# A change to a kernel

A Trainium2 kernel in Tile for eight cores. Each change is traced through the code before it is run; then its result is given, and at the end why.

## The inputs

From the reference program:

~~~python
D_MODEL = 2048
BATCH = 1
SEQ = 256
DEPTH = 2
HEAD_DIM = 128
BLOCK = 128
A_HEADS = D_MODEL // (2 * HEAD_DIM)
DILATED_GROUPS = ((128, 1), (512, 4), (2048, 16))
B_HEADS = D_MODEL // (2 * HEAD_DIM)
MLA_Q_LORA = 512
MLA_KV_LORA = 256
MLA_NOPE = 128
MLA_ROPE = 64
MLA_V = 128
C_HEADS = D_MODEL // HEAD_DIM
PEER_HEADS = 8
PEER_N_KEYS = 128
PEER_N_EXPERTS = PEER_N_KEYS * PEER_N_KEYS
PEER_TOPK = 16
PEER_QUERY_DIM = 256
PEER_HALF = PEER_QUERY_DIM // 2
PEER_CHUNK = 128
ROPE_THETA = 10000.0
LN_EPS = 1e-5
RMS_EPS = 1e-6
NEG_INF = -1e30
DN_ALPHA = (2 * DEPTH) ** 0.25
DN_BETA = (8 * DEPTH) ** -0.25
N_EVEN = (DEPTH + 1) // 2
N_ODD = DEPTH // 2
A_QKV = 3 * A_HEADS * HEAD_DIM
EVEN_IN = A_QKV + MLA_Q_LORA + MLA_KV_LORA + MLA_ROPE
EVEN_MIX = A_HEADS * HEAD_DIM + B_HEADS * MLA_V
ODD_IN = 3 * C_HEADS * HEAD_DIM
ODD_MIX = C_HEADS * HEAD_DIM
kernel_name = "hybrid_dilated_mla_stickbreak_peer_deepnorm"
_drawn_inputs = setup_float32
def setup_float32(seed: int = 0) -> dict:
    key = jax.random.key(0)
    ks = jax.random.split(key, 16)
    f32 = jnp.float32
    def nrm(k, shape, scale):
        return jax.random.normal(k, shape, f32) * scale
    return {
        "x": nrm(ks[0], (BATCH, SEQ, D_MODEL), 1.0),
        "a_w_in": nrm(ks[1], (N_EVEN, D_MODEL, EVEN_IN), D_MODEL ** -0.5),
        "b_q_norm": 1.0 + nrm(ks[2], (N_EVEN, MLA_Q_LORA), 0.01),
        "b_w_q_b": nrm(ks[3], (N_EVEN, MLA_Q_LORA, B_HEADS * (MLA_NOPE + MLA_ROPE)), MLA_Q_LORA ** -0.5),
        "b_kv_norm": 1.0 + nrm(ks[4], (N_EVEN, MLA_KV_LORA), 0.01),
        "b_w_kv_b": nrm(ks[5], (N_EVEN, MLA_KV_LORA, B_HEADS * (MLA_NOPE + MLA_V)), MLA_KV_LORA ** -0.5),
        "ab_w_out": nrm(ks[6], (N_EVEN, EVEN_MIX, D_MODEL), DN_BETA * EVEN_MIX ** -0.5),
        "c_w_in": nrm(ks[7], (N_ODD, D_MODEL, ODD_IN), D_MODEL ** -0.5),
        "c_w_out": nrm(ks[8], (N_ODD, ODD_MIX, D_MODEL), DN_BETA * ODD_MIX ** -0.5),
        "peer_w_query": nrm(ks[9], (DEPTH, D_MODEL, PEER_HEADS * PEER_QUERY_DIM), D_MODEL ** -0.5),
        "peer_sub_keys": nrm(ks[10], (DEPTH, PEER_HEADS, 2, PEER_N_KEYS, PEER_HALF), PEER_HALF ** -0.5),
        "peer_u": nrm(ks[11], (DEPTH, PEER_N_EXPERTS, D_MODEL), D_MODEL ** -0.5),
        "peer_v": nrm(ks[12], (DEPTH, PEER_N_EXPERTS, D_MODEL), DN_BETA),
        "ln_gain": 1.0 + nrm(ks[13], (DEPTH, 2, D_MODEL), 0.01),
        "ln_bias": nrm(ks[14], (DEPTH, 2, D_MODEL), 0.01),
    }
def setup_float32(seed=0):
    import zlib
    import numpy as np
    out = dict(_drawn_inputs(seed))
    spreads = {}
    factors = {'b_q_norm': 5.438, 'b_kv_norm': 4.971}
    for name, (base, spread) in spreads.items():
        noise = np.random.default_rng([zlib.crc32(name.encode()), seed]).standard_normal(out[name].shape)
        drawn = base * np.exp(spread * noise) if base else spread * noise
        out[name] = __import__('jax').numpy.asarray(drawn.astype(out[name].dtype))
    for name, factor in factors.items():
        out[name] = (out[name] * factor).astype(out[name].dtype)
    return out
def setup_inputs():
    return {k: jnp.asarray(v).astype(jnp.bfloat16) for k, v in setup_float32(0).items()}
~~~

## The kernel

This version passes the check below. Parts that the changes do not touch are left out, as marked.

~~~python
import math
from contextlib import ExitStack
import numpy as np
import ml_dtypes
import concourse.bass as bass
from concourse import mybir
BF = mybir.dt.bfloat16
HF = mybir.dt.float16
F32 = mybir.dt.float32
U32 = mybir.dt.uint32
AF = mybir.ActivationFunctionType
OP = mybir.AluOpType
AX = mybir.AxisListType
ALPHA = 4.0 ** 0.25
LN_EPS = 1e-5
RMS_EPS = 1e-6
NEG = -1e30
GROUPS = [list(range(8))]
CORES = ("core_a", "core_b", "hbm")
def input_shard_spec():
    return {
        "b_w_q_b": (None, None, CORES),
        "b_w_kv_b": (None, None, CORES),
        "c_w_out": (None, CORES, None),
        "peer_w_query": (None, None, CORES),
        "peer_sub_keys": (None, CORES, None, None, None),
        "peer_u": (None, CORES, None),
        "peer_v": (None, CORES, None),
    }
def _constants():
    t = np.arange(256)
    def tables(half):
        inv = 10000.0 ** (-np.arange(half, dtype=np.float64) / half)
        ang = (t[:, None].astype(np.float32) * inv[None, :].astype(np.float32)).astype(np.float64)
        return np.cos(ang), np.sin(ang)
    def by_chunk(a):
        return a.reshape(2, 128, -1).transpose(1, 0, 2).reshape(128, -1)
# ... lines 38 to 58 left out
LP=[None]
class Weave:
    def __init__(self):
        self.now = self.dve = self.act = self.dma = 0.0
        self.flags = {}
        self.chains = []
    def add(self, gen, prio):
        self.chains.append([prio, 0.0, None, gen])
        self.chains.sort(key=lambda c: c[0])
    def mark(self, name, after=0.0):
        print("MARK %-10s now %.1f dve %.1f act %.1f -> %.1f" % (name, self.now+8.7, self.dve+8.7, self.act+8.7, max(self.now,self.dve,self.act)+after+8.7))
        self.flags[name] = max(self.now, self.dve, self.act) + after
    def mark_at(self, name, t):
        self.flags[name] = t
    def load(self, name, cost):
        self.dma = max(self.dma, self.now) + cost
        self.flags[name] = self.dma + 2.0
    def sent(self, name, pe=0.0, dve=0.0, act=0.0, cost=1.5, after=0.0):
        t = self.now + pe
        for e, d in ((self.dve, dve), (self.act, act)):
            if d:
                t = max(e, t) + d
        self.flags["s_" + name] = t
        self.dma = max(self.dma, t + 0.4) + cost
        self.flags[name] = self.dma + 1.7 + after + (1.0 if "begun" in self.flags else 0.0)
        print("MARK SENT_%-10s now %.1f sent %.1f dma %.1f -> %.1f" % (name, self.now+8.7, t+8.7, self.dma+8.7, self.flags[name]+8.7))
    def _due(self, c):
        t = c[1]
        for n in c[2] or ():
            if isinstance(n, float):
                t = max(t, n)
                continue
            if n not in self.flags:
                return None
            t = max(t, self.flags[n])
        return t
    def run(self):
        while self.chains:
            due = [(self._due(c), c) for c in self.chains]
            ready = [c for t, c in due if t is not None and t <= self.now]
            if not ready:
                ts = [t for t, c in due if t is not None]
                assert ts, [c[2] for c in self.chains]
                self.now = min(ts)
                continue
            c = ready[0]
# ... lines 105 to 109 left out
            if isinstance(r, tuple):
                c[1], c[2] = self.now, r
                continue
            if r.get("pe"): print("PECE", LP[0], "%.2f" % (self.now + r.get("pe") + 8.7), "%.2f" % r.get("pe"), c[0], c[3].__name__)
            pe, dve, act, lat = (r.get(k, 0.0) for k in ("pe", "dve", "act", "lat"))
            self.now += pe
            self.dve, self.act = max(self.dve, self.now), max(self.act, self.now)
            t = self.now
            if dve:
                self.dve = max(self.dve, self.now) + dve
                t = self.dve
            if act:
                self.act = max(self.act, t) + act
                t = max(t, self.act)
            c[1], c[2] = (t if r.get("wait", True) else self.now) + lat, None
def kernel(tc, ins, outs):
    nc = tc.nc
# ... lines 127 to 129 left out
    id_d = nc.inline_tensor(const["id"], name="own_id")
    lat_d = nc.inline_tensor(const["lat"], name="own_lat")
    dil_d = nc.inline_tensor(const["dil"], name="own_dil")
    late_d = nc.inline_tensor(const["late"], name="own_late")
    CH = range(2)
    M = 0.0665
    U = dict
    W = Weave()
    dep = mybir.DependencyInfo(mybir.DependencyClass.Sync, mybir.DependencyReason.DATA)
    with ExitStack() as es:
        cp = es.enter_context(tc.sbuf_pool(name="cp", bufs=1))
        xp = es.enter_context(tc.sbuf_pool(name="xp", bufs=1))
        utp = es.enter_context(tc.sbuf_pool(name="utp", bufs=16))
        stp = es.enter_context(tc.sbuf_pool(name="stp", bufs=10))
        usp = es.enter_context(tc.sbuf_pool(name="usp", bufs=3))
        bigp = es.enter_context(tc.sbuf_pool(name="bigp", bufs=4))
        pp = es.enter_context(tc.sbuf_pool(name="pp", bufs=1))
        lp = es.enter_context(tc.sbuf_pool(name="lp", bufs=1))
        w0_cm = tc.sbuf_pool(name="w0", bufs=1)
        w0 = w0_cm.__enter__()
        wp = None
        ps_t = es.enter_context(tc.psum_pool(name="ps_t", bufs=3))
        ps_m = es.enter_context(tc.psum_pool(name="ps_m", bufs=3))
        ps_s = es.enter_context(tc.psum_pool(name="ps_s", bufs=2))
        x_f = [xp.tile([128, 1024], F32, name=f"x_f{c}") for c in CH]
        ff = [xp.tile([128, 8, 256], HF, name=f"ff{c}") for c in CH]
        pr = [xp.tile([16, 8, 48], HF, name=f"pr{c}") for c in CH]
        gr = [xp.tile([128, 8, 256], HF, name=f"gr{c}") for c in CH]
        lat_f = [x_f[c][:, 0:832] for c in CH]
        x_all = [x_f[c][:].bitcast(HF).rearrange("p (r k t) -> p k r t", r=8, t=16) for c in CH]
        es.enter_context(tc.manual_schedule())
        last_pe = [None]
        def mm(o_, l_, r_, first, last):
            last_pe[0] = nc.tensor.matmul(o_, l_, r_, start=first, stop=last)
            LP[0] = last_pe[0].ins.name
            return last_pe[0]
        def mmx(o_, l_, c, k, first, last):
            mm(o_.rearrange("p (r t) -> p r t", t=16), l_, x_all[c][:, k], first, last)
        a_w = ins["a_w_in"]
        idb_t = cp.tile([128, 128], BF, name="idb_t")
# ... lines 170 to 172 left out
        def load_x(c):
            t_ = bigp.tile([128, 2048], BF, name="x_nat", tag="big")
            nc.sync.dma_start(out=t_[:], in_=ins["x"][0, c * 128 : (c + 1) * 128, :])
            x_nat.append(t_)
        load_x(0)
        w_lat = utp.tile([128, 16, 104], BF, name="w_lat", tag="ut")
# ... lines 179 to 184 left out
        def load_wa(s, after=None):
            t_ = utp.tile([128, 16, 128], BF, name="w_a", tag="ut")
            d = nc.sync.dma_start(
                out=t_[:],
                in_=a_w[0, :, bass.ds(pid * 128 + 1024 * s, 128)].rearrange("(k p) n -> p k n", p=128),
            )
            w_a.append(t_)
            if after is not None:
                tc.add_manual_dep(d.ins, after.ins.name, dep, reason="the latents go first")
            W.load(f"wa{s}", 2.9)
# ... lines 195 to 197 left out
        W.dma = 7.1
        cl, cd, ct = (cp.tile([128, const[n].shape[1]], F32, name="c_" + n) for n in ("lat", "dil", "late"))
        gains = w0.tile([6, 128], BF, name="gains")
        nc.gpsimd.dma_start(out=gains[0:4, :], in_=ins["b_q_norm"][0].rearrange("(c p) -> c p", p=128))
        nc.gpsimd.dma_start(out=gains[4:6, :], in_=ins["b_kv_norm"][0].rearrange("(c p) -> c p", p=128))
        ln_raw = w0.tile([128, 128], BF, name="ln_raw")
        nc.gpsimd.dma_start(out=ln_raw[0:64, :], in_=ins["ln_gain"].rearrange("l s (k p) -> (l s k) p", p=128))
        nc.gpsimd.dma_start(out=ln_raw[64:128, :], in_=ins["ln_bias"].rearrange("l s (k p) -> (l s k) p", p=128))
        wq_raw = w0.tile([128, 4, 192], BF, name="wq_raw")
        wkv_raw = w0.tile([128, 2, 256], BF, name="wkv_raw")
        x_own = usp.tile([128, 2048], BF, name="x_own", tag="uraw")
        cos_m, sin_m = (cl[:, i * 64 : i * 64 + 64].rearrange("p (c i) -> p c i", c=2) for i in range(2))
        idf = cl[:, 128:256]
        idh = cl[:, 256:320].bitcast(HF)
        mask_b = cl[:, 320:576].bitcast(BF).rearrange("p (c k) -> p c k", c=2)
        cos_a, sin_a = (cd[:, i * 128 : i * 128 + 128].rearrange("p (c i) -> p c i", c=2) for i in range(2))
        mask_a = cd[:, 256:768].rearrange("p (c k) -> p c k", c=2)
        tri, ones, inv = ct[:, 0:128], ct[:, 128:256], ct[:, 256:384]
        iota4 = ct[:, 384:640].bitcast(HF).rearrange("p (n f) -> p n f", f=4)
        mask_c = ct[:, 640:896].bitcast(BF).rearrange("p (c k) -> p c k", c=2)
        half = cp.tile([128, 16], F32, name="half")
        nc.vector.memset(half[:], -0.5)
        pm_inv = cp.tile([128, 2], F32, name="pm_inv")
        nc.vector.memset(pm_inv[:, 0:1], 1.0 / 2048)
        nc.vector.memset(pm_inv[:, 1:2], -1.0 / 2048)
        euler = cp.tile([128, 16], F32, name="euler")
        nc.vector.memset(euler[:], math.e)
        cat = [pp.tile([128, 2, 128], HF, name=f"cat{c}") for c in CH]
        gT = cp.tile([128, 6], F32, name="gT")
        lnp = cp.tile([128, 2, 2, 2, 16], F32, name="lnp")
        lat = [w0.tile([128, 104], F32, name=f"lat{c}") for c in CH]
        wqb = utp.tile([128, 4, 192], F32, name="wqb", tag="ut")
        wkvb = utp.tile([128, 2, 256], F32, name="wkvb", tag="ut")
        qkT = w0.tile([128, 2, 256], HF, name="qkT")
        va = w0.tile([128, 2, 128], HF, name="va")
        rs = w0.tile([128, 2, 4], F32, name="rs")
        vb = w0.tile([128, 2, 128], HF, name="vb")
        mT = w0.tile([128, 2, 256], F32, name="mT")
        mR = w0.tile([64, 2, 256], F32, name="mR")
        slots = iter(range(99))
        all_recv = [b[c][:] for c in CH for b in (x_f, ff, pr, gr)]
        cc = es.enter_context(tc.collective(replica_groups=GROUPS, shared_outs=all_recv, sems=29))
        def send(dst, src, **pattern):
            sem = cc.sems[next(slots)]
            n = cc.remote_dma_broadcast_einops(dst, src, remote_sem=sem, **pattern)
            cc.wait_inc(sem, n, acquire=[dst])
        warm = cp.tile([128, 128], BF, name="warm")
        nc.vector.memset(warm[:], 0.0)
        xT = [None, None]
        xn = [None, None]
        hold = {}
        def start():
            for c in CH:
                yield (f"x{c}",)
                xT[c] = bigp.tile([128, 16, 128], BF, name="xT", tag="big")
                for g in range(2):
                    tp = ps_t.tile([128, 8, 128], BF, name="tp", tag="tp")
                    for i in range(8):
                        k = g * 8 + i
                        nc.tensor.transpose(tp[:, i, :], x_nat[c][:, k * 128 : (k + 1) * 128], idb)
                    eng = nc.vector.tensor_copy if g == 0 else nc.scalar.copy
                    eng(out=xT[c][:, g * 8 : g * 8 + 8, :], in_=tp[:])
                yield U(pe=1.2, lat=0.8)
                yield ("wlat",)
                pl = ps_m.tile([128, 104], F32, name="pl", tag="mm")
                for k in range(16):
                    mm(pl[:], xT[c][:, k, :], w_lat[:, k, :], k == 0, k == 15)
                hold[c] = nc.vector.tensor_copy(out=lat[c][:], in_=pl[:])
                send(lat_f[c].rearrange("p (r f) -> p r f", r=8), lat[c][:], repeat="R p f -> S p R f")
                W.sent(f"lat{c}", pe=1.0, dve=0.2, cost=1.2)
                W.mark(f"xT{c}")
                W.mark(f"held{c}")
                yield U(pe=1.0)
            yield ("sm0",)
            tpp = ps_t.tile([128, 256], BF, name="tpp", tag="tp")
            nc.tensor.transpose(tpp[:, 0:6], gains[:, :], idb[0:6, 0:6])
            nc.tensor.transpose(tpp[:, 128:256], ln_raw[:, :], idb)
            nc.vector.tensor_copy(out=gT[:], in_=tpp[:, 0:6])
            nc.vector.tensor_copy(out=lnp[:].rearrange("p a l s k -> p (a l s k)"), in_=tpp[:, 128:256])
            for c in range(4):
                if c < 2:
                    nc.vector.tensor_scalar(wqb[:, c, :], wq_raw[:, c, :], gT[:, c : c + 1], None, OP.mult)
                else:
                    nc.scalar.activation(wqb[:, c, :], wq_raw[:, c, :], AF.Copy, scale=gT[:, c : c + 1])
            for c in range(2):
                nc.scalar.activation(wkvb[:, c, :], wkv_raw[:, c, :], AF.Copy, scale=gT[:, 4 + c : 5 + c])
            W.mark("wqb", 1.0)
            yield U(pe=0.2, dve=0.7, act=1.0)
        def own_x():
            yield ("xo",)
            tpo = ps_t.tile([128, 16, 32], BF, name="tpo", tag="tp")
            for k in range(16):
                nc.tensor.transpose(tpo[:, k, :], x_own[0:32, k * 128 : (k + 1) * 128], idb[0:32, 0:32])
            for c in CH:
                xn[c] = pp.tile([128, 16, 16], F32, name="xn", tag="xn", bufs=4)
                nc.vector.tensor_copy(out=xn[c][:], in_=tpo[:, :, c * 16 : c * 16 + 16])
            W.mark("xn")
            yield U(pe=0.5, dve=0.7)
        def softmax_av(c, z, mask, scale, v_b, dst, z_pe):
            w = 128 * (c + 1)
            s_ = w0.tile([128, 256], F32, name="s_", tag="s_", bufs=2)
            nc.vector.scalar_tensor_tensor(s_[:, :w], z, scale, mask[:, c, :w], OP.mult, OP.add)
            st = w0.tile([128, 4], F32, name="st", tag="sst", bufs=4)
            nc.vector.tensor_reduce(st[:, 1:2], s_[:, :w], axis=AX.X, op=OP.max, negate=True)
            nc.scalar.activation(s_[:, :w], s_[:, :w], AF.Exp, bias=st[:, 1:2], scale=1.0, accum_out=st[:, 2:3])
            yield U(pe=z_pe, dve=0.55 + 0.2 * c, act=0.3 + 0.1 * c, lat=0.15)
            nc.vector.reciprocal(st[:, 3:4], st[:, 2:3])
            pb = w0.tile([128, 256], HF, name="pb", tag="pb", bufs=2)
            nc.vector.tensor_scalar(pb[:, :w], s_[:, :w], st[:, 3:4], None, OP.mult)
            yield U(dve=0.4, lat=0.1)
            tp_ = ps_t.tile([128, 2, 128], HF, name="tpa", tag="tp")
            pT = w0.tile([128, 2, 128], HF, name="pT", tag="pT", bufs=2)
            for kt in range(c + 1):
                nc.tensor.transpose(tp_[:, kt, :], pb[:, kt * 128 : (kt + 1) * 128], idh)
            nc.vector.tensor_copy(out=pT[:, : c + 1], in_=tp_[:, : c + 1])
            yield U(pe=0.1, dve=0.2, lat=0.2)
            po = ps_s.tile([128, 128], F32, name="po", tag="sm")
            for kt in range(c + 1):
                mm(po[:], v_b[:, kt, :], pT[:, kt, :], kt == 0, kt == c)
            nc.scalar.copy(out=dst, in_=po[:])
            yield U(pe=0.1, act=0.2, lat=0.2)
        def dilated(c):
            pq = ps_m.tile([128, 2, 128], F32, name="pq", tag="mm")
            qk = w0.tile([128, 2, 2, 64], HF, name="qk", tag="qk", bufs=2)
            for s in range(3):
                yield (f"xT{c}", f"wa{s}") + (("dil0",) if c else ())
                if s == 2:
                    pq = ps_m.tile([128, 1, 128], F32, name="pqv", tag="mm")
                for k in range(16):
                    mm(pq[:, s % 2, :], xT[c][:, k, :], w_a[s][:, k, :], k == 0, k == 15)
                    if k % 4 == 3 and k < 15:
                        yield U(pe=4 * 0.07)
                if s == 2:
                    nc.scalar.copy(out=va[:, c, :], in_=pq[:, 0, :])
                yield U(pe=4 * 0.07)
                if s != 1:
                    continue
                yield ("rope",) + (("A0",) if c else ())
                by_half = lambda t: t.rearrange("p s (h i) -> p (s h) i", h=2)
                cb_ = cos_a[:, c, None, :].to_broadcast([128, 4, 64])
                sb_ = sin_a[:, c, None, :].to_broadcast([128, 4, 64])
                ra = w0.tile([128, 2, 2, 64], F32, name="ra", tag="ra")
                rb = w0.tile([128, 2, 2, 64], F32, name="rb", tag="rb")
# ... lines 341 to 348 left out
            tq = ps_t.tile([128, 2, 128], HF, name="tq", tag="tp")
            for s in range(2):
                nc.tensor.transpose(tq[:, s, :], qk[:, s].rearrange("p h i -> p (h i)"), idh)
            nc.scalar.copy(out=qkT[:, :, c * 128 : (c + 1) * 128], in_=tq[:])
            yield U(pe=0.15, act=0.3, lat=0.15)
            z = ps_s.tile([128, 256], F32, name="z", tag="sm")
            w = 128 * (c + 1)
# ... lines 356 to 358 left out
        def latent(c):
            yield (f"lat{c}", "wqb", "cl") + (("mla0",) if c else ())
            latv = lat_f[c]
            latT = bigp.tile([128, 6, 128], F32, name="latT", tag="big")
            for g in range(2):
                tl = ps_m.tile([128, 3, 128], F32, name="tl", tag="mm")
# ... lines 365 to 368 left out
            junk = w0.tile([128, 512], F32, name="junk", tag="junk")
# ... lines 370 to 378 left out
            pq = ps_m.tile([128, 192], F32, name="pq2", tag="mm")
            for i in range(4):
                mm(pq[:], latT[:, i, :], wqb[:, i, :], i == 0, i == 3)
            qk_ = w0.tile([128, 2, 192], F32, name="qk_", tag="qk_", bufs=2)
            nc.scalar.activation(qk_[:, 0, 0:128], pq[:, 0:128], AF.Copy, scale=rs[:, c, 0:1])
            rr = w0.tile([128, 2, 64], F32, name="rr", tag="rr", bufs=2)
# ... lines 385 to 388 left out
            ra = w0.tile([128, 2, 2, 32], F32, name="rma", tag="rma")
            rb = w0.tile([128, 2, 2, 32], F32, name="rmb", tag="rmb")
# ... lines 391 to 394 left out
            nc.vector.tensor_tensor(qk_[:, :, 160:192], rb[:, :, 0, :], ra[:, :, 1, :], OP.add)
            yield U(pe=1.6, dve=1.2, wait=False)
            pk = ps_m.tile([128, 256], F32, name="pk2", tag="mm")
            for i in range(2):
                mm(pk[:], latT[:, 4 + i, :], wkvb[:, i, :], i == 0, i == 1)
            nc.scalar.activation(qk_[:, 1, 0:128], pk[:, 0:128], AF.Copy, scale=rs[:, c, 1:2])
            nc.scalar.activation(vb[:, c, :], pk[:, 128:256], AF.Copy, scale=rs[:, c, 1:2])
            yield U(pe=1.1, act=0.3, lat=0.1)
            W.mark(f"mla{c}")
            tn = ps_m.tile([128, 2, 128], F32, name="tn", tag="mm")
            tr = ps_s.tile([128, 2, 128], F32, name="tr", tag="sm")
# ... lines 406 to 408 left out
            nc.vector.tensor_copy(out=mT[:, :, c * 128 : (c + 1) * 128], in_=tn[:])
            nc.scalar.copy(out=mR[:, :, c * 128 : (c + 1) * 128], in_=tr[0:64])
            yield U(pe=0.5, dve=0.35, lat=0.2)
            z = ps_s.tile([128, 256], F32, name="z", tag="sm")
            w = 128 * (c + 1)
            mm(z[:, :w], mT[:, 0, c * 128 : w], mT[:, 1, :w], True, False)
            mm(z[:, :w], mR[:, 0, c * 128 : w], mR[:, 1, :w], False, True)
            yield from softmax_av(c, z[:, :w], mask_b, 192.0 ** -0.5, vb, cat[c][:, 1, :], 0.6 + 0.5 * c)
            W.mark(f"B{c}")
        wo, wgt, skT = {}, {}, {}
        free = [True]
        def paced(name, cost, tile_, src):
            if free[0]:
                nc.sync.dma_start(out=tile_, in_=src)
                W.load(name, cost)
                return
            yield (W.dma - 1.7,)
            d = nc.sync.dma_start(out=tile_, in_=src)
            tc.add_manual_dep(d.ins, last_pe[0].ins.name, dep, reason="paced loads")
            W.load(name, cost)
        def load_cols(name, src, store, pool=None, tag="st"):
            v = src.rearrange("(k p) n -> p k n", p=128)
            tiles = []
            for h in range(2):
                tiles.append((pool or stp).tile([128, 8, 256], BF, name="w" + name[0], tag=tag))
                yield from paced(name if h else name + "h", 1.59, tiles[h][:], v[:, h * 8 : h * 8 + 8, :])
            store[name] = lambda k, a=0, b=256: tiles[k // 8][:, k % 8, a:b]
        def load_wo(l):
            wo[l] = []
            for i in range(2):
                wo[l].append(stp.tile([128, 2048], BF, name="w_o", tag="st"))
                src = ins["ab_w_out"][0, bass.ds(pid * 128 + 1024 * i, 128), :] if l == 0 else ins["c_w_out"][0, i * 128 : (i + 1) * 128, :]
                yield from paced(f"wo{l}" if i else f"wo{l}h", 1.59, wo[l][i][:], src)
        def load_wq(l):
            yield from load_cols(f"q{l}", ins["peer_w_query"][l], wgt)
            skT[l] = lp.tile([128, 2, 128], BF, name="skr", tag="skr", bufs=2)
            yield from paced(f"wq{l}", 0.4, skT[l][:], ins["peer_sub_keys"][l, 0].rearrange("s n k -> n s k"))
        raws = {}
        def load_u(l, e):
            pool, tag = (utp, "ut") if e < 4 else (usp, "uraw")
            raws[l, e] = pool.tile([128, 2048], BF, name="uraw", tag=tag)
            yield from paced(f"u{l}_{e}", 1.59, raws[l, e][:], ins["peer_u"][l, e * 128 : (e + 1) * 128, :])
        def load_v(l, j8):
            src = ins["peer_v"][l, :, j8 * 256 : (j8 + 1) * 256]
            yield from load_cols(f"v{l}_{j8}", src, wgt, *(() if j8 < 4 else (utp, "ut")))
        def load_wc(s_):
            yield from load_cols(f"c{s_}", ins["c_w_in"][0, :, bass.ds(pid * 256 + 2048 * s_, 256)], wgt)
        def loads():
# ... lines 457 to 461 left out
            yield ("held0",)
            load_wa(0, hold[0])
            yield ("held1",)
            load_wa(1, hold[1])
            nc.sync.dma_start(out=cd[:, 0:256], in_=dil_d[:, 0:256])
            W.load("rope", 0.4)
            load_wa(2)
            nc.sync.dma_start(out=cd[:, 256:768], in_=dil_d[:, 256:768])
            W.load("dil", 0.8)
            yield from load_u(0, 0)
            yield from load_wo(0)
            for c in CH:
                nc.sync.dma_start(out=x_own[c * 16 : c * 16 + 16, :], in_=ins["x"][0, bass.ds(pid * 16 + c * 128, 16), :])
            W.load("xo", 0.4)
            yield from load_u(0, 1)
            nc.sync.dma_start(out=ct[:], in_=late_d[:, :])
            W.load("late", 1.5)
            yield from load_u(0, 2)
            free[0] = False
            yield ("s_mix0_0",)
            yield from load_wq(0)
            for l in range(2):
                if l == 1:
                    yield ("H0_10",)
                    for j8 in range(4, 8):
                        yield from load_v(0, j8)
                    yield from load_wc(0)
                for e in range(0 if l else 3, 16):
                    if e == 3 and l == 1:
                        for s_ in (1, 2):
                            yield (f"V0_1b{s_ - 1}",)
                            yield from load_wc(s_)
                        yield ("V0_1b2",)
                        yield from load_wo(l)
                    if e == 7 and l == 1:
                        yield ("V0_1b3",)
                        yield from load_wq(l)
                    if e == 5 and l == 0:
                        yield ("s_x00_0",)
                    if e == 6 and l == 0:
                        yield ("xn",)
                    if e >= 7:
                        yield (f"tu{l}_{e - 3}",)
                    yield from load_u(l, e)
                if l == 0:
                    for j8 in range(4):
                        yield from load_v(0, j8)
            yield ("in1_1",)
            for j8 in range(4):
                yield from load_v(1, j8)
            yield ("H1_10",)
            for j8 in range(4, 8):
                yield from load_v(1, j8)
        def mix_out(c, l):
            part = bigp.tile([128, 8, 16, 16], HF, name="part", tag="big")
            pk = part[:].rearrange("p s k t -> p k s t")
            for g in range(4):
                po = ps_m.tile([128, 4, 128], F32, name="py", tag="mm")
                for kk in range(4):
                    k = g * 4 + kk
                    for i in range(2):
                        mm(po[:, kk, :], wo[l][i][:, k * 128 : (k + 1) * 128], cat[c][:, i, :], i == 0, i == 1)
                eng = nc.scalar.copy if g % 2 else nc.vector.tensor_copy
                eng(out=pk[:, g * 4 : g * 4 + 4], in_=po[:].rearrange("p k (s t) -> p k s t", t=16))
                if g == 3:
                    send(ff[c][:], part[:].rearrange("p s k t -> p s (k t)"), rearrange="R p S f -> S p R f")
                    W.sent(f"mix{l}_{c}", pe=8 * M, act=0.8)
                yield U(pe=8 * M, dve=0.0 if g % 2 else 0.6, act=0.6 if g % 2 else 0.0, wait=g == 3)
            yield (f"mix{l}_{c}",)
        def layer_norm(c, l, which):
            yq = lp.tile([128, 2, 16, 16], F32, name="yq", tag="yq", bufs=2)
            fl = lambda a: a.rearrange("p k t -> p (k t)")
            on_pe = (l, which) == (0, 0) or (l, which, c) == (1, 1, 1)
            if on_pe:
                for h in range(2):
# ... lines 537 to 539 left out
                    pf = ps_s.tile([128, 128], F32, name="pf", tag="sm")
# ... lines 541 to 544 left out
                    if h == 0:
                        yield U(pe=0.53, dve=0.2, wait=False)
            else:
                f_ = ff[c]
                nc.vector.tensor_tensor(f_[:, 0:4], f_[:, 0:4], f_[:, 4:8], OP.add)
# ... lines 550 to 553 left out
            rd = lp.tile([128, 2, 16], F32, name="rd", tag="rd", bufs=2)
            for q in range(2):
                nc.vector.tensor_reduce(rd[:, q], yq[:, q].rearrange("p k t -> p t k"), axis=AX.X, op=OP.add)
            yield U(pe=0.53, dve=1.1, lat=0.2) if on_pe else U(dve=2.8, lat=0.2)
            pst = ps_s.tile([128, 32], F32, name="pst", tag="sm")
            mm(pst[0:16, 16:18], rd[:, 0, :], pm_inv[:], True, True)
            mm(pst[0:16, 18:19], rd[:, 1, :], pm_inv[:, 0:1], True, True)
            mm(pst[:, 0:16], inv, rd[:, 0, :], True, True)
            ms = lp.tile([16, 4], F32, name="ms", tag="ms", bufs=2)
            nc.vector.tensor_copy(out=ms[:, 0:2], in_=pst[0:16, 17:19])
            nc.vector.scalar_tensor_tensor(ms[:, 2:3], pst[0:16, 16:17], ms[:, 0:1], ms[:, 1:2], OP.mult, OP.add)
            nc.vector.tensor_scalar(ms[:, 2:3], ms[:, 2:3], 0.0, LN_EPS, OP.max, OP.add)
            nc.gpsimd.tensor_tensor(ms[:, 3:4], ms[:, 2:3], half[0:16, 0:1], OP.pow)
            yc = lp.tile([128, 16, 16], F32, name="yc", tag="yc", bufs=2)
            nc.vector.tensor_tensor(yc[:], yq[:, 0], pst[:, None, 0:16].to_broadcast([128, 16, 16]), OP.subtract)
            nc.vector.tensor_tensor(yc[:], yc[:], lnp[:, 0, l, which, :, None].to_broadcast([128, 16, 16]), OP.mult)
            yield U(pe=0.3, dve=1.6, lat=0.2)
            pbc = ps_s.tile([128, 16], F32, name="pbc", tag="sm")
            mm(pbc[:], ms[:, 3:4].to_broadcast([16, 128]), idf[0:16, 0:16], True, True)
            rstd = lambda n: pbc[:, None, :].to_broadcast([128, n, 16])
            bias = lnp[:, 1, l, which, :, None].to_broadcast([128, 16, 16])
            msg = lp.tile([128, 16, 16], HF, name="msg", tag="msg", bufs=2)
            if (l, which) != (1, 1):
# ... lines 577 to 579 left out
                xn[c] = pp.tile([128, 16, 16], F32, name="xn", tag="xn", bufs=4)
# ... lines 581 to 585 left out
            ob = bigp.tile([16, 2048], BF, name="ob", tag="big")
            for h in range(2):
# ... lines 588 to 590 left out
                for g in range(2):
                    tp_ = ps_t.tile([16, 512], HF, name="tout", tag="tp")
                    for i in range(4):
                        nc.tensor.transpose(tp_[:, i * 128 : (i + 1) * 128], msg[:, h * 8 + g * 4 + i, :], idh)
                    o = h * 1024 + g * 512
                    (nc.scalar.copy if g else nc.vector.tensor_copy)(out=ob[:, o : o + 512], in_=tp_[:])
# ... lines 597 to 601 left out
        def route(l, c):
            yield (f"wq{l}", "skT" + str(l))
            pq = ps_m.tile([128, 2, 128], F32, name="pqq", tag="mm")
# ... lines 605 to 607 left out
            qT = wp.tile([128, 2, 128], HF, name="qT", tag="qT")
# ... lines 609 to 611 left out
            s = wp.tile([128, 2, 128], F32, name="sc", tag="sc")
            psc = ps_s.tile([128, 2, 128], F32, name="psc", tag="sm")
# ... lines 614 to 617 left out
            v = wp.tile([128, 2, 16], F32, name="v16", tag="v16", bufs=2)
            ix = wp.tile([128, 2, 16], U32, name="ix", tag="ix", bufs=2)
            cand = wp.tile([128, 16, 16], F32, name="cand", tag="cand", bufs=1)
            ts = wp.tile([128, 16], F32, name="ts", tag="ts", bufs=2)
            sel = wp.tile([128, 16], U32, name="sel", tag="sel", bufs=2)
            def top16(*jobs):
                alts = [wp.tile([128, n], F32, name="alt", tag=f"alt{n}", bufs=len(jobs)) for _, _, _, n in jobs]
                for vals, _, src, _ in jobs:
                    nc.vector.max(vals[:, 0:8], src)
                for vals, idx, src, _ in jobs:
                    nc.vector.max_index(idx[:, 0:8], vals[:, 0:8], src)
                for alt, (vals, _, src, _) in zip(alts, jobs):
                    nc.vector.match_replace(alt[:], vals[:, 0:8], src, -3.0e38)
                for alt, (vals, _, _, _) in zip(alts, jobs):
                    nc.vector.max(vals[:, 8:16], alt[:])
                for alt, (vals, idx, _, _) in zip(alts, jobs):
                    nc.vector.max_index(idx[:, 8:16], vals[:, 8:16], alt[:])
# ... lines 635 to 638 left out
            msg = wp.tile([128, 3, 16], HF, name="pmsg", tag="pmsg", bufs=2)
            sm = wp.tile([128, 2], F32, name="smx", tag="smx", bufs=2)
            ex = wp.tile([128, 16], F32, name="ex", tag="ex", bufs=2)
# ... lines 642 to 644 left out
            ab = wp.tile([128, 2, 16], U32, name="ab", tag="ab", bufs=2)
            nc.vector.tensor_scalar(ab[:, 0], sel[:], 4, None, OP.logical_shift_right)
            nc.vector.tensor_scalar(ab[:, 1], sel[:], 15, None, OP.bitwise_and)
            abf = wp.tile([128, 2, 16], HF, name="abf", tag="abf", bufs=2)
            nc.vector.tensor_copy(out=abf[:], in_=ab[:])
            ixf = wp.tile([128, 2, 16], HF, name="ixf", tag="ixf", bufs=2)
            nc.vector.tensor_copy(out=ixf[:], in_=ix[:])
            iot = iota4[:, 0:16, 0]
            for d_ in range(2):
                oh = wp.tile([128, 16, 16], HF, name="oh", tag="oh", bufs=2)
# ... lines 655 to 666 left out
        def gate(l, c):
            yield (f"pr{l}_{c}",) + ((f"g{l}_0",) if c else ())
            prc = wp.tile([16, 3, 8, 16], HF, name="prc", tag="prc")
            nc.vector.tensor_copy(out=prc[:], in_=pr[c][:].rearrange("p r (d j) -> p d r j", d=3))
            yield U(dve=0.3, lat=0.1)
            tp_ = ps_t.tile([128, 3, 16], HF, name="tpr", tag="tp")
            for d_ in range(3):
                nc.tensor.transpose(tp_[:, d_, :], prc[:, d_].rearrange("p r j -> p (r j)"), idh[0:16, 0:16])
            tri_ = wp.tile([128, 3, 4, 4], HF, name="prT", tag="prT", bufs=2)
            nc.vector.tensor_copy(out=tri_[:].rearrange("p d a f -> p d (a f)"), in_=tp_[:])
            yield U(pe=0.1, dve=0.1, lat=0.1)
            ohs = []
            spread = lambda d_: tri_[:, d_, :, None, :].to_broadcast([128, 4, 128, 4])
            for d_ in range(2):
                oh = wp.tile([128, 4, 128, 4], HF, name="ohd", tag=f"ohd{d_}")
# ... lines 682 to 686 left out
                ohs.append(oh)
            yield U(lat=1.0)
            gp = bigp.tile([128, 8, 16, 16], HF, name="gp", tag="big")
            for q in range(4):
                pg = ps_m.tile([128, 4, 128], F32, name="pg", tag="mm")
                for t in range(4):
                    mm(pg[:, t, :], ohs[1][:, q, :, t], ohs[0][:, q, :, t], True, True)
                dst = gp[:, :, :, q * 4 : q * 4 + 4].rearrange("p s i t -> p t s i")
                eng = nc.scalar.copy if q % 2 else nc.vector.tensor_copy
                eng(out=dst, in_=pg[:].rearrange("p t (s i) -> p t s i", s=8))
                if q == 3:
                    send(gr[c][:], gp[:].rearrange("p s i t -> p s (i t)"), rearrange="R p S f -> S p R f")
                    W.sent(f"gr{l}_{c}", pe=4 * M, act=0.7)
                yield U(pe=4 * M, dve=0.0 if q % 2 else 0.6, act=0.6 if q % 2 else 0.0, wait=q == 3)
            for h in range(2):
                yield (f"H{l}_{c}{h}", f"gr{l}_{c}")
                hv = hb[c][:, h * 8 : h * 8 + 8, :].rearrange("p i (r t) -> p r i t", t=16)
                gv = gr[c][:].rearrange("p r (i t) -> p r i t", t=16)[:, :, h * 8 : h * 8 + 8]
                nc.vector.tensor_tensor(hv, hv, gv, OP.mult)
                yield U(dve=1.1)
            W.mark(f"g{l}_{c}")
        uts = {}
        def transpose_u(l):
            yield ("H0_11",) if l else ("A0",)
            for e in range(16):
                if l and e == 8:
                    yield ("V0_1",)
                if not l and e == 10:
                    yield ("A0", "A1", "B1")
                yield (f"u{l}_{e}",) + ()
                uts[l, e] = utp.tile([128, 16, 128], BF, name="ut", tag="ut")
                for h in range(2):
                    tp_ = ps_t.tile([128, 8, 128], BF, name="tu", tag="tp")
                    for i in range(8):
                        k = h * 8 + i
                        nc.tensor.transpose(tp_[:, i, :], raws[l, e][:, k * 128 : (k + 1) * 128], idb)
                    dst = uts[l, e][:, h * 8 : h * 8 + 8, :]
                    on_act = W.act + 0.9 < W.dve + 0.6
                    (nc.scalar.copy if on_act else nc.vector.tensor_copy)(out=dst, in_=tp_[:])
                    if h:
                        W.mark(f"tu{l}_{e}", 0.8)
                    yield U(pe=0.55, act=0.9 if on_act else 0.0, dve=0.0 if on_act else 0.6, wait=False)
        def keys_T(l):
            yield (f"wq{l}",)
            tp_ = ps_t.tile([128, 2, 128], BF, name="tsk", tag="tp")
            for h in range(2):
                nc.tensor.transpose(tp_[:, h, :], skT[l][:, h, :], idb)
            skT[l] = lp.tile([128, 2, 128], BF, name="skT", tag="skT", bufs=2)
            nc.vector.tensor_copy(out=skT[l][:], in_=tp_[:])
            W.mark(f"skT{l}")
            yield U(pe=0.15, dve=0.3)
        def experts(l, c):
            yield (f"x{l}0_{c}",)
            hb[c] = bigp.tile([128, 16, 128], HF, name="hb", tag="big")
            for e in range(16):
                yield (f"tu{l}_{e}",)
                ph = ps_m.tile([128, 128], F32, name="ph", tag="mm")
                for k in range(16):
                    mmx(ph[:], uts[l, e][:, k, :], c, k, k == 0, k == 15)
                nc.scalar.activation(hb[c][:, e, :], ph[:], AF.Gelu)
                if e % 8 == 7:
# ... lines 748 to 750 left out
            part = bigp.tile([128, 8, 16, 16], HF, name="part", tag="big")
            for k in range(16):
                if k % 2 == 0:
                    yield (f"v{l}_{k // 2}",)
                pv = ps_m.tile([128, 128], F32, name="pv", tag="mm")
                for e in range(16):
                    mm(pv[:], wgt[f"v{l}_{k // 2}"](e, (k % 2) * 128, (k % 2) * 128 + 128), hb[c][:, e, :], e == 0, e == 15)
                nc.scalar.copy(out=part[:, :, k, :], in_=pv[:].rearrange("p (s t) -> p s t", t=16))
                if k % 2:
                    W.mark(f"V{l}_{c}b{k // 2}", 16 * M)
                if (l, c) == (1, 1) and k % 8 == 7:
                    h = k // 8
                    send(ff[c][:, :, h * 128 : h * 128 + 128], part[:, :, h * 8 : h * 8 + 8].rearrange("p s k t -> p s (k t)"), rearrange="R p S f -> S p R f")
                    W.sent(f"ff1_1{h}", pe=16 * M, act=0.2, cost=0.8)
                    if h:
                        W.mark("V1_1")
                        W.mark("ff1_1")
                elif k == 15:
                    send(ff[c][:], part[:].rearrange("p s k t -> p s (k t)"), rearrange="R p S f -> S p R f")
                    W.mark(f"V{l}_{c}", 0.3 + 16 * M)
                    W.sent(f"ff{l}_{c}", pe=16 * M, act=0.2)
                yield U(pe=16 * M)
        qk2 = [None, None]
        v2 = [None]
        def in_proj(c):
            pv, pq = None, None
            for i in range(6):
                yield (f"c{i // 2}",)
                if i % 4 == 0:
                    po = ps_m.tile([128, 4, 128], F32, name="pqc", tag="mm")
                    pq, pv = (pq, po) if i else (po, pv)
                for k in range(16):
                    mmx(po[:, i % 4, :], wgt[f"c{i // 2}"](k, (i % 2) * 128, (i % 2) * 128 + 128), c, k, k == 0, k == 15)
                if i == 3:
                    qk2[c] = wp.tile([128, 4, 128], HF, name="qk2", tag="qk2", bufs=2)
                    nc.vector.tensor_copy(out=qk2[c][:], in_=pq[:])
                if i == 5:
                    vT = wp.tile([128, 2, 128], HF, name="vT", tag="vT")
                    nc.scalar.copy(out=vT[:], in_=pv[:, 0:2])
                yield U(pe=16 * M, dve=0.6 if i == 3 else 0.0, act=0.3 if i == 5 else 0.0, lat=0.2 if i == 5 else 0.0)
            tv = ps_t.tile([128, 2, 128], HF, name="tv", tag="tp")
            for j in range(2):
                nc.tensor.transpose(tv[:, j, :], vT[:, j, :], idh)
            nc.scalar.copy(out=v2[0][:, c, :], in_=tv[:].rearrange("p j t -> p (j t)"))
            W.mark(f"in1_{c}")
        def stick(c):
            nk = c + 1
            zm = wp.tile([128, 2, 2, 128], F32, name="zm", tag="zm")
            sp = wp.tile([128, 2, 2, 128], F32, name="sp", tag="sp")
            pz = ps_s.tile([128, 2, 2, 128], F32, name="pz", tag="sm")
# ... lines 801 to 806 left out
            nc.scalar.activation(sp[:, :nk], zm[:, :nk], AF.Softplus)
            yield U(pe=0.3, dve=0.4 * nk, act=1.8, lat=0.2)
            pc = ps_s.tile([128, 2, 2, 128], F32, name="pc", tag="sm")
            fl = lambda a: a.rearrange("p h t -> p (h t)")
            mm(fl(pc[:, 0]), tri, fl(sp[:, 0]), True, nk == 1)
            if nk == 2:
                mm(fl(pc[:, 0]), ones, fl(sp[:, 1]), False, True)
                mm(fl(pc[:, 1]), tri, fl(sp[:, 1]), True, True)
            nc.vector.tensor_tensor(zm[:, :nk], zm[:, :nk], pc[:, :nk], OP.subtract)
            at = wp.tile([128, 2, 2, 128], HF, name="at", tag="at")
            nc.scalar.activation(at[:, :nk], zm[:, :nk], AF.Exp)
            yield U(pe=0.6 if c == 0 else 1.6, dve=0.6, act=1.8, lat=0.2)
            po = ps_s.tile([128, 2, 128], F32, name="po", tag="sm")
            for h in range(2):
                for kt in range(nk):
                    mm(po[:, h, :], v2[0][:, kt, h * 128 : (h + 1) * 128], at[:, kt, h, :], kt == 0, kt == nk - 1)
            nc.scalar.copy(out=cat[c][:], in_=po[:])
            yield U(pe=0.3, act=0.4, lat=0.2)
        def chunk(c):
# ... lines 826 to 840 left out
        def swap():
            nonlocal wp
            yield ("A0", "A1", "B0", "B1", "xn")
            w0_cm.__exit__(None, None, None)
            wp = es.enter_context(tc.sbuf_pool(name="wp", bufs=1, reuse_waits="tile"))
            v2[0] = wp.tile([128, 2, 256], HF, name="v2")
            W.mark("begun")
# ... lines 848 to 862 left out
        def bulk(c):
            for l in range(2):
                yield from experts(l, c)
        def bulk_u():
            for l in range(2):
                yield from transpose_u(l)
        def keep_warm(until):
            while until not in W.flags:
                pw = ps_s.tile([128, 128], F32, name="pw", tag="sm")
                mm(pw[:], warm[:], warm[:], True, True)
                yield U(pe=0.18)
        def keep_warm_last():
            yield ("V1_1",)
            yield from keep_warm("out1")
# ... lines 877 to 883 left out
~~~

## The check

Each version is built for the chip and then run in the instruction-level simulator with its race detector on. The run must end, and the outputs must be finite and agree with the reference within bounds. A version can fail by a data race, a semaphore race, a deadlock, NaN or inf, wrong values, a read of memory that it has not written, or a refusal by the build. The simulator fills memory that was never written with NaN and refuses most reads of bytes that still belong to an earlier tile. Tile gives a tile its slot at its first write; tiles of one tag take their slots in the order in which the code first writes them, while other ready work may be reordered; a deadlock over slots is found when the kernel is built. The race detector takes semaphore waits and drains, with what follows from them, as order. Queue order serves between TensorE's matmuls and transposes, except in the row-tile case below; on another engine it does not order a compute instruction's write after an earlier compute instruction's read, whatever the distance. It also counts as data races, when nothing orders them, two engines on one PSUM bank and 32-partition quadrant, reads included; two matmuls from different row tiles of one tiling mode into one bank and quadrant; and two Pool instructions in which different Q7 cores both read or both write the same 16 partitions, the cores being counted from each operand's start partition. A wait on an engine's compute instruction covers its earlier compute instructions. Most reads of SBUF or PSUM bytes last written under another tensor's name are refused, padding included.

## Change 1, to the kernel above

~~~diff
--- before.py
+++ after.py
@@ -148,7 +148,7 @@
         w0_cm = tc.sbuf_pool(name="w0", bufs=1)
         w0 = w0_cm.__enter__()
         wp = None
-        ps_t = es.enter_context(tc.psum_pool(name="ps_t", bufs=3))
+        ps_t = es.enter_context(tc.psum_pool(name="ps_t", bufs=6))
         ps_m = es.enter_context(tc.psum_pool(name="ps_m", bufs=3))
         ps_s = es.enter_context(tc.psum_pool(name="ps_s", bufs=2))
         x_f = [xp.tile([128, 1024], F32, name=f"x_f{c}") for c in CH]
@@ -250,14 +250,14 @@
             for c in CH:
                 yield (f"x{c}",)
                 xT[c] = bigp.tile([128, 16, 128], BF, name="xT", tag="big")
-                for g in range(2):
-                    tp = ps_t.tile([128, 8, 128], BF, name="tp", tag="tp")
-                    for i in range(8):
-                        k = g * 8 + i
+                for g in range(4):
+                    tp = ps_t.tile([128, 4, 128], BF, name="tp", tag="tp")
+                    for i in range(4):
+                        k = g * 4 + i
                         nc.tensor.transpose(tp[:, i, :], x_nat[c][:, k * 128 : (k + 1) * 128], idb)
-                    eng = nc.vector.tensor_copy if g == 0 else nc.scalar.copy
-                    eng(out=xT[c][:, g * 8 : g * 8 + 8, :], in_=tp[:])
-                yield U(pe=1.2, lat=0.8)
+                    eng = nc.scalar.copy if g % 2 else nc.vector.tensor_copy
+                    eng(out=xT[c][:, g * 4 : g * 4 + 4, :], in_=tp[:])
+                yield U(pe=1.2, lat=0.7)
                 yield ("wlat",)
                 pl = ps_m.tile([128, 104], F32, name="pl", tag="mm")
                 for k in range(16):
@@ -477,6 +477,7 @@
             nc.sync.dma_start(out=ct[:], in_=late_d[:, :])
             W.load("late", 1.5)
             yield from load_u(0, 2)
+            yield from load_u(0, 3)
             free[0] = False
             yield ("s_mix0_0",)
             yield from load_wq(0)
@@ -486,7 +487,7 @@
                     for j8 in range(4, 8):
                         yield from load_v(0, j8)
                     yield from load_wc(0)
-                for e in range(0 if l else 3, 16):
+                for e in range(0 if l else 4, 16):
                     if e == 3 and l == 1:
                         for s_ in (1, 2):
                             yield (f"V0_1b{s_ - 1}",)
@@ -496,7 +497,7 @@
                     if e == 7 and l == 1:
                         yield ("V0_1b3",)
                         yield from load_wq(l)
-                    if e == 5 and l == 0:
+                    if e == 8 and l == 0:
                         yield ("s_x00_0",)
                     if e == 6 and l == 0:
                         yield ("xn",)
@@ -715,17 +716,19 @@
                     yield ("A0", "A1", "B1")
                 yield (f"u{l}_{e}",) + ()
                 uts[l, e] = utp.tile([128, 16, 128], BF, name="ut", tag="ut")
-                for h in range(2):
-                    tp_ = ps_t.tile([128, 8, 128], BF, name="tu", tag="tp")
-                    for i in range(8):
-                        k = h * 8 + i
+                for h in range(4):
+                    while min(W.act, W.dve) > W.now + 0.5:
+                        yield U(lat=0.1)
+                    tp_ = ps_t.tile([128, 4, 128], BF, name="tu", tag="tp")
+                    for i in range(4):
+                        k = h * 4 + i
                         nc.tensor.transpose(tp_[:, i, :], raws[l, e][:, k * 128 : (k + 1) * 128], idb)
-                    dst = uts[l, e][:, h * 8 : h * 8 + 8, :]
-                    on_act = W.act + 0.9 < W.dve + 0.6
+                    dst = uts[l, e][:, h * 4 : h * 4 + 4, :]
+                    on_act = W.act + 0.48 < W.dve + 0.33
                     (nc.scalar.copy if on_act else nc.vector.tensor_copy)(out=dst, in_=tp_[:])
-                    if h:
+                    if h == 3:
                         W.mark(f"tu{l}_{e}", 0.8)
-                    yield U(pe=0.55, act=0.9 if on_act else 0.0, dve=0.0 if on_act else 0.6, wait=False)
+                    yield U(pe=4 * M, act=0.48 if on_act else 0.0, dve=0.0 if on_act else 0.33, wait=False)
         def keys_T(l):
             yield (f"wq{l}",)
             tp_ = ps_t.tile([128, 2, 128], BF, name="tsk", tag="tp")
~~~

### Trace

1. The hunks, in order.
- `ps_t` goes from `bufs=3` to `bufs=6`. `ps_m` stays at 3 and `ps_s` at 2. This touches PSUM banks and the tag "tp".
- `start`: two transposes groups of 8 per chunk become four groups of 4. Tile `tp` goes from [128, 8, 128] BF (2048 bytes a partition) to [128, 4, 128] BF (1024 bytes). The copies alternate DVE and ACT, and `lat` is 0.7.
- `loads`: `load_u(0, 3)` moves ahead of `free[0] = False`. The loop for l = 0 starts at 4.
- `loads`: for l = 0 the wait on "s_x00_0" moves from e == 5 to e == 8.
- `transpose_u`: four groups of 4 instead of two of 8, a new `while` with `yield U(lat=0.1)`, new costs, and the mark at `h == 3`.

2. Index check in `start`. With g = 0, k is 0..3 and the copy writes `xT[c][:, 0:4, :]`. With g = 2, k is 8..11 and the copy writes 8:12. With g = 3, k is 12..15 and it writes 12:16. All 16 blocks of `xT` are written before the matmuls `mm(pl[:], xT[c][:, k, :], ...)`. g = 0 and 2 go to VectorE, 1 and 3 to ScalarE. Both engines may read PSUM, and each tile is written whole by its four transposes, with an even count of 2-byte elements in unit step. The indices hold.

3. Index check in `transpose_u`. With h = 0, k is 0..3; with h = 2, 8..11; with h = 3, 12..15. `dst = uts[l, e][:, h * 4 : h * 4 + 4, :]` matches each group, so all 16 blocks of `uts` are covered. The mark "tu" is made in the last trip, in the same Python step as the copy of h = 3, so a reader is traced after the last write. The values are as before.

4. Could the new `while` never end at build time? `min(W.act, W.dve) > W.now + 0.5` yields `U(lat=0.1)`. In `run` the printed tail sets `c[1]` to `t + lat` with t = `self.now`, and when nothing is ready `self.now = min(ts)` moves forward. The yield adds no DVE or ACT cost, and its `max(self.dve, self.now)` only lifts an idle clock to now. So now gains on the clocks unless other chains add work, and those chains are finite. The loop closes on `self.now = min(ts)`. The dispatch lines of `run` left out are not needed for that.

5. Does the earlier `load_u(0, 3)` find a slot? For e < 4 the pool is `utp`, 16 slots of tag "ut". Before any `uts` the tag holds `w_lat`, three `w_a`, `wqb`, `wkvb` and u0..u3, which is 10, leaving 6. uts0 to uts5 fill those. The slots of `w_lat` and u0..u3 come free as their readers finish, giving 5 more, so uts0 to uts10 fit before the `w_a` slots are needed. At e == 10 the chain yields on ("A0", "A1", "B1"). Moving u3 ahead takes one slot, as it took before. With `free[0]` true, `paced` issues the load without a manual dependency; the tile's slot had no earlier owner that must be waited for. No cycle shows here.

6. Does the moved wait "s_x00_0" open a cycle over `usp`? `usp` has 3 slots. `x_own` takes one, u4 and u5 the others. u6 needs the slot of `x_own`, and `if e == 6 and l == 0: yield ("xn",)` stands before it; "xn" is marked after the copies from `tpo`. u7 needs u4's slot, and `yield (f"tu{l}_{e - 3}",)` waits for "tu0_4". Then e == 8 waits for "s_x00_0" and for "tu0_5". The earlier loads `load_wo(0)` and `load_wq(0)` precede all of these, and nothing printed makes the first norm need u8. The chain that marks "s_x00_0" is partly left out, but its printed inputs (`mix_out`, `layer_norm`) need no later expert load. This closes on the loop's own yields.

7. Do PSUM banks suffice? The sizes are formed from printed tiles.
- `ps_m`, tag "mm": `py`, `pg` and `pqc` are [128, 4, 128] F32, 2048 bytes, one bank. Three slots are 3 banks.
- `ps_s`, tag "sm": `pz` and `pc` are [128, 2, 2, 128] F32, 2048 bytes. Two slots are 2 banks.
- `ps_t`, tag "tp": before, `tp` and `tu` were 2048 bytes, so 3 slots were 3 banks, and 3 + 3 + 2 = 8, all of PSUM.

After the change the largest printed "tp" tiles are `tp`, `tu`, `tpo` [128, 16, 32] BF and `tout` [16, 512] HF, each 1024 bytes. Counted in raw bytes, 6 × 1024 + 6144 + 4096 = 16384, exactly the 16 KiB of a partition that the Trainium skill's PSUM page gives. So the question is whether a slot can be half a bank.

8. It cannot: a PSUM tile is padded to one bank, and two live tiles never share a bank. A slot of 1024 bytes takes 2048. `ps_t` then needs 6 × 2048 = 12288 bytes. The total is 12288 + 6144 + 4096 = 22528 bytes, or 11 banks, against 16384 bytes and 8 banks. All three pools are entered on the same `ExitStack` and stay open for the whole kernel, so none can reuse another's banks. Every pool really uses its tag, so the shortage does not depend on the schedule.

9. Supposing half-bank slots instead, what would follow? Two "tp" slots would share one bank, and TensorE would write one half on all four quadrants while VectorE or ScalarE reads the other. The Trainium skill's PSUM page has any two engines on one bank and quadrant collide even at disjoint columns. In `start` the transposes of g = 1 would run while the VectorE copy of g = 0 reads, with only per-tile dependencies seen. That would be a bank conflict unless the tracker of banks worked across tiles. It is a second route to failure, met only if the pool were placed at all.

10. The weighing. The indices, the loads and the pacing loop close on printed lines. The fault met first is the space: 11 banks asked of 8 while the kernel is built, on every schedule, ahead of any run. The bank conflict of step 9 ranks behind as the alternative should slots be packed by bytes. The forecast is that the build refuses the version for want of PSUM space.

Verdict before the run: the build refuses it (chance of passing: 14 in 100).

### Result

The version was refused by the build.

~~~text
ValueError: Not enough space for pool "ps_m" with 6 kb per partition, max_allocated=0 in MemoryType.PSUM. There was 2 banks left
Pool allocated at kernel.py:181
~~~

## Trying a fix

Steps 7 and 8 found this fault. Each `ps_t` tile is padded to a bank, so `bufs=6` takes 6 of 8 banks; the message's 2 banks left are the rest, and its 6 kb is the 3 banks that `ps_m` asks for. The count of `ps_t` must be 3.

~~~diff
--- before.py
+++ after.py
@@ -149,5 +149,5 @@
         w0 = w0_cm.__enter__()
         wp = None
-        ps_t = es.enter_context(tc.psum_pool(name="ps_t", bufs=6))
+        ps_t = es.enter_context(tc.psum_pool(name="ps_t", bufs=3))
         ps_m = es.enter_context(tc.psum_pool(name="ps_m", bufs=3))
         ps_s = es.enter_context(tc.psum_pool(name="ps_s", bufs=2))
~~~

The pools ask for 3 + 3 + 2 = 8 banks, the whole of PSUM. Each group of four transposes is copied out in the trip that writes it, so three slots rotate without a cycle, and each tile keeps its own bank. The risk is a fault the refusal hid: the earlier expert loads over `utp` and `usp`, or the pacing loop with the left-out lines of `run`. Steps 4 to 6 found none, so a pass is likely. Chance of passing: 86 in 100.

The patched version passed the check.

The pass confirms that three one-bank slots fit beside `ps_m` and `ps_s`, and that the loads and pacing loop run with them; not run on a chip. The patch cures the fault and gives up only the deeper rotation of six "tp" slots, keeping the groups of four. "The count of `ps_t` must be 3" is too strong: beside `ps_m` with 3 slots and `ps_s` with 2, the banks allow at most 3.

## Why change 1 failed

The deciding rule is that Tile pads a PSUM slot smaller than a bank to a whole bank, while the Trainium skill's PSUM page gives 8 banks a partition. Before the change, the counts 3, 3 and 2 filled those banks exactly. Halving `tp` and `tu` therefore freed no bank that further "tp" slots could take.

On a chip. The build refuses this version, so no program exists and nothing reaches a chip.

The trace in hindsight. Step 8 decided it and holds: the padding to a bank settles the question that step 7 left open, where the raw bytes alone would just have fitted. The collision supposed in step 9 needed half-bank slots, so it does not arise, neither in the refused version nor in the patched version. Steps 4 and 6 leaned partly on left-out lines of `run` and `layer_norm`; the patched version keeps the pacing loop and the moved loads, and its pass bears out their conclusions with three "tp" slots.

To carry over. When a change raises a PSUM pool's `bufs`, even together with smaller tiles, count whole banks per slot over every tag of all open PSUM pools against 8, because a tile smaller than 2048 bytes a partition still takes a full bank.
